# A change to a kernel

A Trainium2 kernel in raw Bass. Each change is traced through the code before it is run; then its result is given, and at the end why.

## The inputs

From the reference program:

~~~python
D_MODEL = 1024
BATCH = 1
SEQ = 512
DEPTH = 1
GRID_W = 64
N_MEM = 256
EPS = 1e-6
Q_BLOCK = 128
NA_HEADS = 8
NA_HEAD_DIM = 64
NA_WIN_R = 8
NA_WIN_C = 16
MLA_HEADS = 8
MLA_NOPE = 64
MLA_ROPE = 32
MLA_V = 64
MLA_Q_RANK = 384
MLA_KV_RANK = 256
ROPE_BASE = 10000.0
MEM_HEADS = 4
MEM_HEAD_DIM = 128
N_EXPERTS = 16
EC_FACTOR = 2
EXPERT_FF = 1024
NA_W = NA_HEADS * NA_HEAD_DIM
MLA_W = MLA_HEADS * MLA_V
MEM_W = MEM_HEADS * MEM_HEAD_DIM
N_BRANCH = 3
IN_SIZES = [NA_W, NA_W, NA_W, MLA_Q_RANK, MLA_KV_RANK, MLA_ROPE, MEM_W, N_BRANCH * D_MODEL]
IN_COLS = int(sum(IN_SIZES))
IN_SPLITS = [int(v) for v in np.cumsum(IN_SIZES)[:-1]]
kernel_name = 'hybrid_na_mla_mem_ec_block'
_drawn_inputs = setup_inputs
def setup_inputs(seed: int = 0) -> dict:
    key = jax.random.key(seed)
    ks = jax.random.split(key, 24)
    L = DEPTH
    nrm = lambda k, shape: jax.random.normal(k, shape, jnp.float32)
    w = lambda k, shape, fan_in: nrm(k, shape) * (fan_in ** -0.5)
    gain = lambda k, shape: 1.0 + 0.05 * nrm(k, shape)
    return {
        'x': nrm(ks[0], (BATCH, SEQ, D_MODEL)),
        'mem': nrm(ks[1], (BATCH, N_MEM, D_MODEL)),
        'g_mix': gain(ks[2], (L, D_MODEL)),
        'w_in': w(ks[3], (L, D_MODEL, IN_COLS), D_MODEL),
        'na_rpb': 0.1 * nrm(ks[4], (L, NA_HEADS, 2 * NA_WIN_R - 1, 2 * NA_WIN_C - 1)),
        'mla_q_norm': gain(ks[5], (L, MLA_Q_RANK)),
        'w_mla_uq': w(ks[6], (L, MLA_Q_RANK, MLA_HEADS * (MLA_NOPE + MLA_ROPE)), MLA_Q_RANK),
        'mla_kv_norm': gain(ks[7], (L, MLA_KV_RANK)),
        'w_mla_ukv': w(ks[8], (L, MLA_KV_RANK, MLA_HEADS * (MLA_NOPE + MLA_V)), MLA_KV_RANK),
        'g_mem': gain(ks[9], (L, D_MODEL)),
        'w_mem_kv': w(ks[10], (L, D_MODEL, 2 * MEM_W), D_MODEL),
        'w_o_na': w(ks[11], (L, NA_W, D_MODEL), NA_W),
        'w_o_mla': w(ks[12], (L, MLA_W, D_MODEL), MLA_W),
        'w_o_mem': w(ks[13], (L, MEM_W, D_MODEL), MEM_W),
        'w_out': w(ks[14], (L, D_MODEL, D_MODEL), D_MODEL),
        'g_ffn': gain(ks[15], (L, D_MODEL)),
        'w_router': w(ks[16], (L, D_MODEL, N_EXPERTS), D_MODEL),
        'b_router': 0.01 * nrm(ks[17], (L, N_EXPERTS)),
        'w_gate': w(ks[18], (L, N_EXPERTS, D_MODEL, EXPERT_FF), D_MODEL),
        'w_up': w(ks[19], (L, N_EXPERTS, D_MODEL, EXPERT_FF), D_MODEL),
        'w_down': w(ks[20], (L, N_EXPERTS, EXPERT_FF, D_MODEL), EXPERT_FF),
        'g_final': gain(ks[21], (D_MODEL,)),
    }
def setup_inputs(seed=0):
    import zlib
    import numpy as np
    out = dict(_drawn_inputs(seed))
    spreads = {}
    factors = {'g_mix': 3.988,
     'na_rpb': 4.811,
     'mla_q_norm': 8.0,
     'mla_kv_norm': 8.0,
     'g_mem': 7.014,
     'b_router': 64.0,
     'g_ffn': 8.0}
    for name, (base, spread) in spreads.items():
        noise = np.random.default_rng([zlib.crc32(name.encode()), seed]).standard_normal(out[name].shape)
        drawn = base * np.exp(spread * noise) if base else spread * noise
        out[name] = __import__('jax').numpy.asarray(drawn.astype(out[name].dtype))
    for name, factor in factors.items():
        out[name] = (out[name] * factor).astype(out[name].dtype)
    return out
~~~

## The kernel

This version passes the check below. Parts that the changes do not touch are left out, as marked.

~~~python
from contextlib import ExitStack
import numpy as np
import concourse.bass as bass
from concourse import mybir
F32 = mybir.dt.float32
F32R = mybir.dt.float32r
U32 = mybir.dt.uint32
ACT = mybir.ActivationFunctionType
ALU = mybir.AluOpType
AX = mybir.AxisListType
P = 128
D = 1024
S = 512
GRID_W = 64
ROWS = S // GRID_W
N_MEM = 256
EPS = 1e-6
NA_HEADS, NA_DIM = 8, 64
WIN_R, WIN_C = 8, 16
MLA_HEADS, NOPE, ROPE, MLA_V = 8, 64, 32, 64
Q_RANK, KV_RANK = 384, 256
ROPE_BASE = 10000.0
MEM_HEADS, MEM_DIM = 4, 128
N_EXP, FF = 16, 1024
CAP = 2 * S // N_EXP
NA_W = NA_HEADS * NA_DIM
MEM_W = MEM_HEADS * MEM_DIM
MLA_QK = NOPE + ROPE
KB = D // P
TB = S // P
MB = N_MEM // P
PAIRS = N_EXP // 2
HALF = D // 2
C_Q, C_K, C_V = 0, NA_W, 2 * NA_W
C_CQ = 3 * NA_W
C_CKV = C_CQ + Q_RANK
C_KR = C_CKV + KV_RANK
C_QM = C_KR + ROPE
C_GATE = C_QM + MEM_W
MASKED = -1.0e30
QUARTERS = 4
NORM_PARTS = 8
LOWEST = -3.0e38
G_MIX, G_MEM, G_Q, G_KV, G_FFN = 0, KB, 2 * KB, 2 * KB + 3, 2 * KB + 5
GAIN_ROWS = 3 * KB + 5
COLS_PER_TILE = P // ROWS
RPB_R, RPB_C = 2 * WIN_R - 1, 2 * WIN_C - 1
TOEP_U = 3 * COLS_PER_TILE
RPB_PITCH, RPB_PAD = 64, 16
RPB_BUF = ROWS * NA_HEADS * ROWS * RPB_PITCH
SLOT_FIRST, SLOT_PREV, SLOT_MID, SLOT_NEXT, SLOT_LAST = range(5)
SLOTS = [(SLOT_FIRST, 0, True, False), (SLOT_PREV, -1, True, False), (SLOT_MID, 0, True, True),
         (SLOT_NEXT, 1, False, True), (SLOT_LAST, 0, False, True)]
def key_tiles(qb):
    return list(range(max(qb - 1, 0), min(qb + 1, TB - 1) + 1))
def table_slots(qb):
    if qb == 0:
        return SLOT_FIRST, SLOT_NEXT - SLOT_FIRST, 2
    if qb == TB - 1:
        return SLOT_PREV, SLOT_LAST - SLOT_PREV, 2
    return SLOT_PREV, 1, 3
def plan():
    jobs, steps = [], []
    def job(src, c0, n, kb):
        jobs.append((src, c0, n, kb))
        return len(jobs) - 1
    def tile(kind, args, j=None):
        steps.append(("tile", kind, args, j, 0))
    def pieces(kind, args, j, n_k, n):
        cuts = list(range(0, n_k, n))
        return ([[("part", kind, args, j, k, k + n)] for k in cuts[:-1]]
                + [[("tile", kind, args, j, cuts[-1])]])
    def weave(phase, numbers, fillers):
        n = 0
        for i, u in enumerate(numbers):
            steps.append(("unit", u, phase))
            end = len(fillers) * (i + 1) // len(numbers)
            for f in fillers[n:end]:
                steps.extend(f)
            n = end
    steps += [("rms", "mem"), ("split", 0, 0, QUARTERS)]
    for kb in range(KB):
        tile("memT", (kb,))
    steps += [("split", 1, 0, QUARTERS), ("rms", "x")]
    for c in range(2):
        j = job("mem_kv", 256 * c, 256, KB)
        for i in range(2):
            tile("kmem", (2 * c + i, i), j)
        steps.append(("end", j))
    for c in range(2):
        j = job("mem_kv", MEM_W + 256 * c, 256, KB)
        for m in range(MB):
            tile("vmem", (m, c), j)
            for kb in range(2):
                tile("nT", (2 * (MB * c + m) + kb,))
        steps.append(("end", j))
    for kind, c0 in (("qna", C_Q), ("kna", C_K)):
        for c in range(2):
            j = job("in", c0 + 256 * c, 256, KB)
            for i in range(2):
                tile(kind, (2 * c + i, i), j)
            steps.append(("end", j))
    for c in range(2):
        j = job("in", C_V + 256 * c, 256, KB)
        for t in range(TB):
            tile("vna", (t, c), j)
        steps.append(("end", j))
    na, mem, mla = (FIRST_UNIT[b] for b in ("na", "mem", "mla"))
    woven = []
    for kind, c0, i0, n in (("cq", C_CQ, 0, 1), ("cq", C_CQ + P, 1, 2), ("ckv", C_CKV, 0, 2)):
        j = job("in", c0, P * n, KB)
        for i in range(n):
            if (kind, i) == ("ckv", 1):
                woven.append([("tile", "ssq", ("q",), None, 0)])
                norm_q = len(woven) + 1
            woven += pieces(kind, (i0 + i, i), j, KB, 2)
        woven[-1].append(("end", j))
    j = job("in", C_KR - NOPE, MLA_QK, KB)
    woven += pieces("kpe", (), j, KB, 2)
    woven[-1].append(("end", j))
    woven.append([("tile", "ssq", ("kv",), None, 0)])
    norm_kv = len(woven) + 1
    j = job("in", C_QM, 256, KB)
    for i in range(2):
        woven += pieces("qmem", (i, i), j, KB, 2)
    woven[-1].append(("end", j))
    for n in range(NORM_PARTS + 3):
        woven[norm_q + n // 2].append(("norm", "q", n))
    for n in range(NORM_PARTS + 2):
        woven[norm_kv + n // 2].append(("norm", "kv", n))
    weave(0, range(na, mem), woven)
    j = job("in", C_QM + 256, 256, KB)
    woven = []
    for i in range(2):
        woven += pieces("qmem", (2 + i, i), j, KB, 2)
    woven[-1].append(("end", j))
    weave(0, range(mem, mem + TB), woven)
    weave(0, range(mem + TB, mla), [[("rope_load",)], [], [("rotate_key",)], []])
    j = job("uq", 0, 4 * MLA_QK, Q_RANK // P)
    j_kv = job("ukv", 0, 1024, KV_RANK // P)
    weave(0, range(mla, mla + DRAIN), [[("latent", 0, 3)]] + [[("tile", "uq", (i, i), j, 0)] for i in range(3)] + [[]])
    steps.append(("latent", 3, 5))
    tile("uq", (3, 3), j)
    steps.append(("end", j))
    j = job("uq", 4 * MLA_QK, 4 * MLA_QK, Q_RANK // P)
    for i in range(3):
        tile("uk", (i,), j_kv)
    for i in range(4):
        tile("uq", (4 + i, i), j)
        tile("uk", (3 + i,), j_kv)
    tile("uk", (7,), j_kv)
    woven = [[("tile", "vmla", (t,), j_kv, 0)] for t in range(TB)]
    woven[-1] += [("end", j_kv), ("end", j)]
    weave(1, range(mla, mla + COPY_LAG), woven)
    weave(1, range(mla + COPY_LAG, len(UNITS) + DRAIN), [])
    for n, (br, wo) in enumerate(((0, "o_na"), (2, "o_mem"), (1, "o_mla"))):
        for half in range(2):
            j = job(wo, 512 * half, 512, 4)
            for i in range(4):
                tile("o", (br, i), j)
            steps.append(("end", j))
            for c in range(2):
                j = job("in", C_GATE + br * D + 512 * half + 256 * c, 256, KB)
                for i in range(2):
                    tile("gate", (n, 4 * half + 2 * c + i, i), j)
                steps.append(("end", j))
    for c in range(4):
        j = job("out", 256 * c, 256, KB)
        for t in range(TB):
            tile("out", (t, c), j)
        steps.append(("end", j))
        for kb in range(2 * c - 4, 2 * c - 2):
            if kb >= 0:
                steps.append(("route", kb))
        for kb in range(2 * c - 2, 2 * c):
            if kb >= 0:
                steps.append(("turn_h", kb))
    for kb in (4, 5):
        steps.append(("route", kb))
    for kb in (6, 7):
        steps.append(("turn_h", kb))
    for kb in (6, 7):
        steps.append(("route", kb))
    ordered, queued = [], []
    for n, st in enumerate(steps):
        if st[0] == "end":
            ordered += queued
            queued = []
            if st[1] + 2 < len(jobs):
                if any(later[0] == "unit" for later in steps[n + 1:n + 3]):
                    queued = [("split", st[1] + 2, q, q + 1) for q in range(QUARTERS)]
                else:
                    ordered.append(("split", st[1] + 2, 0, QUARTERS))
            continue
        if queued and (st[0] == "latent" or st[0] in ("tile", "part") and st[3] == queued[0][1]):
            ordered += queued
            queued = []
        ordered.append(st)
        if queued and st[0] == "unit":
            ordered.append(queued.pop(0))
    steps = ordered
    return jobs, steps
def units_of(branch):
    if branch == "mem":
        return [(branch, g, qb, None) for g in range(2) for qb in range(TB)]
    return [(branch, g, qb, hp) for g in range(4) for qb in range(TB) for hp in range(2)]
UNITS, FIRST_UNIT, GROUPS = [], {}, []
for _br in ("na", "mem", "mla"):
    FIRST_UNIT[_br] = len(UNITS)
    UNITS += units_of(_br)
    _n = 4 if _br == "mem" else 8
    GROUPS += [(_br, g, u, u + _n) for g, u in enumerate(range(FIRST_UNIT[_br], len(UNITS), _n))]
NORM_LAG, TURN_LAG, COPY_LAG, VALUE_LAG, OUT_LAG = 1, 2, 3, 4, 5
DRAIN = OUT_LAG
PHASES = [(0, FIRST_UNIT["mla"]), (FIRST_UNIT["mla"], len(UNITS))]
def unit_at(step, lag=0):
    _, i, phase = step
    first, end = PHASES[phase]
    return i - lag if first <= i - lag < end else None
def group_ending(step, lag):
    u = unit_at(step, lag)
    return next((n for n, g in enumerate(GROUPS) if u is not None and g[3] - 1 == u), None)
def copier(u):
    return int(u % 4 == 3)
def copies_until(u, which):
    return sum(copier(v) == which for v in range(u))
def group_of(u):
    return next(n for n, g in enumerate(GROUPS) if g[2] <= u < g[3])
def width_of(branch, qb):
    return P * len(key_tiles(qb)) if branch == "na" else S
def build(nc, ins, out):
    jobs, steps = plan()
    n_jobs = len(jobs)
    acc_of, part_acc, y_acc, bank_of = {}, {}, {}, {}
    n_acc = 0
    banks = [0, 1, 2]
    open_tile, open_y = None, None
    for n, st in enumerate(steps):
        if st[0] in ("tile", "part"):
            if st[4] == 0:
                open_tile = (banks.pop(0), [])
            open_tile[1].append(n)
            if st[0] == "tile":
                acc_of[n] = n_acc
                part_acc.update((m, n_acc) for m in open_tile[1])
                bank_of[n_acc] = open_tile[0]
                banks.append(open_tile[0])
                n_acc += 1
        elif st[0] == "unit" and unit_at(st, VALUE_LAG) is not None:
            u = unit_at(st, VALUE_LAG)
            br, _, qb, hp = UNITS[u]
            if br == "mem":
                if qb == TB - 1:
                    y_acc[group_of(u)] = n_acc
# ... lines 255 to 267 left out
    def uses_until(b, n):
        return sum(bank_of[a] == b for a in range(n))
    acc_at = {}
    for n, st in enumerate(steps):
        if st[0] == "tile":
            acc_at[(st[1],) + st[2]] = acc_of[n]
    job_end = {st[3]: acc_of[n] + 1 for n, st in enumerate(steps) if st[0] == "tile" and st[3] is not None}
    last_gate = max(a for k, a in acc_at.items() if k[0] == "gate")
    n_phase = [y_acc[5] + 2, y_acc[9] + 1]
    with ExitStack() as ctx:
        base = -(-nc.sbuf_base // 64) * 64
        def at(name, shape, off, dt=F32):
            return nc.alloc_sbuf_tensor_at(name, shape, dt, offset=base + off)
        K = 1024
# ... lines 282 to 308 left out
        ckv_lo = at("ckv_lo", [P, 2, S], 184 * K, F32R)
        q_mla = at("q_mla", [MLA_QK, MLA_HEADS, S], 120 * K)
        k_mla = at("k_mla", [MLA_QK, MLA_HEADS, S], 140 * K)
        v_mla = at("v_mla", [P, TB, MLA_HEADS * MLA_V], 112 * K)
        rope_cs = at("rope_cs", [MLA_QK, 2, S], 136 * K)
        probs = [at(f"probs{i}", [P, S], (200 + 2 * i) * K) for i in range(3)]
        square = [at(f"square{i}", [P, S], (148 + 2 * i) * K) for i in range(3)]
        rope_a = at("rope_a", [MLA_QK, S], 112 * K)
        rope_b = at("rope_b", [MLA_QK, S], 114 * K)
        y_hi, y_lo = {}, {}
        for g in range(4):
# ... lines 320 to 337 left out
        R = 176 * K
# ... lines 339 to 361 left out
        SM = 206 * K
# ... lines 363 to 373 left out
        bank = [ctx.enter_context(nc.psum_tensor(f"bank{i}", [P, 512], F32)) for i in range(8)]
        ACC, SC, TR = bank[0:3], bank[3:6], bank[6:8]
        rpb_rows = nc.dram_tensor("rpb_rows", (ROWS, NA_HEADS * ROWS, RPB_PITCH), F32, kind="Internal").ap()
        hn_rows = nc.dram_tensor("hn_rows", (S, D), F32, kind="Internal").ap()
        def sem(name):
            return ctx.enter_context(nc.semaphore(name))
        gains_in, rpb_zeroed, rpb_in, toep_in = (sem(x) for x in ("gains_in", "rpb_zeroed", "rpb_in", "toep_in"))
        mem_in = [sem(f"mem_in{m}") for m in range(MB)]
        x_in = [sem(f"x_in{t}") for t in range(TB)]
        rope_in, bias_in, resid_in, route_in = (sem(x) for x in ("rope_in", "bias_in", "resid_in", "route_in"))
        raw_in = [sem(f"raw_in{i}") for i in range(2)]
        w_hi_ready, w_lo_ready = sem("w_hi_ready"), sem("w_lo_ready")
# ... lines 386 to 391 left out
        sq_ready, latent_hi = sem("sq_ready"), sem("latent_hi")
        latent_ready, rope_ready, kpe_spread = sem("latent_ready"), sem("rope_ready"), sem("kpe_spread")
        score_done, max_done, exp_done, p_ready, t_done = (sem(x) for x in ("score_done", "max_done", "exp_done", "p_ready", "t_done"))
        pt_done = [sem("pt_done_act"), sem("pt_done_dve")]
        silu_ready, gate_used, merged_hi, merged_lo = sem("silu_ready"), sem("gate_used"), sem("merged_hi"), sem("merged_lo")
        dve_seq = sem("dve_seq")
# ... lines 398 to 408 left out
        fin_g_in, fin_sq, fin_root, fin_inv, fin_ready, out_done = (sem(x) for x in ("fin_g_in", "fin_sq", "fin_root", "fin_inv", "fin_ready", "out_done"))
        w_src = {"in": ins["w_in"][0], "mem_kv": ins["w_mem_kv"][0], "uq": ins["w_mla_uq"][0],
                 "ukv": ins["w_mla_ukv"][0], "o_na": ins["w_o_na"][0], "o_mla": ins["w_o_mla"][0],
                 "o_mem": ins["w_o_mem"][0], "out": ins["w_out"][0]}
# ... lines 413 to 415 left out
        def job_shape(j):
            return jobs[j][3], jobs[j][2]
        def w_view(t, j):
            kb, n = job_shape(j)
            return t[:, 0:kb * n].rearrange("p (k n) -> p k n", k=kb)
        def wait_read(eng, n):
            for b in range(3):
                if uses_until(b, n) > 0:
                    eng.wait_ge(acc_free[b], uses_until(b, n))
        def wait_tile_read(eng, a):
            eng.wait_ge(acc_free[bank_of[a]], use_of[a] + 1)
        def wait_acc_bank(eng, a):
            if use_of[a] > 0:
                eng.wait_ge(acc_free[bank_of[a]], use_of[a])
        def quarters(j, q, end):
            n = jobs[j][2] * jobs[j][3] // QUARTERS
            return slice(n * q, n * end)
        def y_part(parts, br, g, hp):
            return parts[{"na": 0, "mla": 1, "mem": 2}[br], 2 * g + hp if br == "mem" else g]
        def probs_out(eng, u, which):
            br, _, qb, hp = UNITS[u]
            g = group_of(u)
            eng.wait_ge(t_done, u + 1)
            first = next(v for v in range(GROUPS[g][2], GROUPS[g][3]) if copier(v) == which)
            if u == first and GROUPS[g][:2] == ("mla", 0):
                eng.wait_ge(acc_done, acc_at["vmla", TB - 1] + 1)
            elif u == first and g >= 2:
                eng.wait_ge(acc_done, y_acc[g - 2] + (2 if GROUPS[g - 2][0] == "mem" else 1))
            buf = probs_t[g % 2]
            cols = slice(P * qb, P * qb + P)
            if br == "mem":
                dst = buf[:, :, 0:2, cols]
                src = TR[u % 2][:].rearrange("p (a b n) -> p a b n", a=2, b=2)
# ... lines 449 to 456 left out
        def tok_banks(t):
            return (bank[2], bank[3]) if t % 2 == 0 else (bank[6], bank[7])
        block = ctx.enter_context(nc.Block())
        @block.sync
        def _(sp):
            def load_job(j):
                src, c0, n, kb = jobs[j]
                if j >= 2:
                    sp.wait_ge(w_lo_ready, QUARTERS * (j - 1))
                sp.dma_start(w_view(w_raw[j % 2], j),
                             w_src[src][:, c0:c0 + n].rearrange("(k p) n -> p k n", p=P)).then_inc(raw_in[j % 2], 16)
            for m in range(MB):
                sp.dma_start(mem_tok[:, m, :], ins["mem"][0, P * m:P * m + P, :]).then_inc(mem_in[m], 16)
            load_job(0)
            for row, name, n in ((G_MIX, "g_mix", KB), (G_MEM, "g_mem", KB), (G_Q, "mla_q_norm", 3),
# ... lines 472 to 499 left out
            def load_gate_up(e, i, c):
                src = ins[("w_gate", "w_up")[c // 2]][0, e, (c % 2) * 512:(c % 2 + 1) * 512, :]
                sp.dma_start(gu_w[i][c][:], src.rearrange("(k p) n -> p k n", p=P)).then_inc(gu_in[i][c], 16)
            def load_down(e, c):
                src = ins["w_down"][0, e, c * 512:(c + 1) * 512, :]
                sp.dma_start(down_w[c][:], src.rearrange("(k p) n -> p k n", p=P)).then_inc(down_in[c], 16)
# ... lines 506 to 519 left out
            def next_gate_up(j, i, m):
                sp.wait_ge(chunk_used, 6 * j + (3 * i - 5 + m))
                load_gate_up(2 * j + i, i, 2 * m)
                sp.wait_ge((gate_mm, up_mm)[m], 2 * j + (i - 1))
                load_gate_up(2 * j + i, i, 2 * m + 1)
            def next_down(j, i):
                sp.wait_ge(chunk_used, 6 * j + 3 * i)
                load_down(2 * j + i, 0)
                sp.wait_ge(down_mm, 2 * j + i)
                load_down(2 * j + i, 1)
# ... lines 530 to 550 left out
        def _(pool):
# ... lines 552 to 578 left out
            pool.wait_ge(rope_ready, 1)
            pool.wait_ge(exp_done, FIRST_UNIT["mla"])
            pool.wait_ge(acc_done, n_phase[0])
            for h in range(MLA_HEADS):
                pool.tensor_copy(k_mla[NOPE:MLA_QK, h, :], k_pe[NOPE:MLA_QK, :]).then_inc(kpe_spread, 1)
            pool.wait_ge(gate_used, 3 * KB)
            pool.iota(tok_int[:], pattern=[[1, S]], base=0, channel_multiplier=0).then_inc(pool_seq, 1)
# ... lines 586 to 595 left out
        def _(act):
            def split_hi(j, q, end):
                if q == 0:
                    act.wait_ge(raw_in[j % 2], 16 * (j // 2 + 1))
                    if j >= 2:
                        act.wait_ge(acc_done, job_end[j - 2])
                part = quarters(j, q, end)
                act.activation(w_hi[j % 2][:, part], w_raw[j % 2][:, part], ACT.Copy).then_inc(w_hi_ready, end - q)
            def root_table(n):
                act.activation(stat[:, 61 + n:62 + n], eps_col[:], ACT.Sqrt)
            def rms(which):
                tok, loaded, s0, cnt = (mem_tok, mem_in, 0, MB) if which == "mem" else (x_tok, x_in, MB, TB)
                for t in range(cnt):
                    act.wait_ge(loaded[t], 16)
                    if s0 + t > 0:
                        act.wait_ge(sumsq_done, s0 + t)
                    act.activation(junk[:], tok[:, t, :], ACT.Square, accum_out=stat[:, s0 + t:s0 + t + 1]).then_inc(sumsq_done, 1)
                act.wait_ge(sumsq_done, s0 + cnt)
                act.activation(stat[:, 8 + s0:8 + s0 + cnt], stat[:, s0:s0 + cnt], ACT.Sqrt, scale=1.0 / D, bias=eps_col[:]).then_inc(root_done, 1)
            act.wait_ge(const_ready, 2)
            root_table(0)
            act.wait_ge(zeros_ready, 1)
            act.dma_start(rpb_rows.rearrange("a b n -> (a b n)").rearrange("(p n) -> p n", p=P), rpb_zeros[:]).then_inc(rpb_zeroed, 16)
            n_hi = n_copy = n_out = n_gate = 0
            n_units = 0
            for n, st in enumerate(steps):
                if st[0] == "split":
                    split_hi(*st[1:])
                    continue
                if st[0] == "rms":
                    rms(st[1])
                    continue
                if st[0] == "rope_load":
                    act.wait_ge(max_done, FIRST_UNIT["mem"])
                    act.dma_start(rope_cs[NOPE:MLA_QK, 0, :], ins["rope_cos"]).then_inc(rope_in, 16)
                    act.dma_start(rope_cs[NOPE:MLA_QK, 1, :], ins["rope_sin"]).then_inc(rope_in, 16)
                    continue
                if st[0] == "latent":
                    act.wait_ge(latent_ready, 5)
                    act.wait_ge(acc_done, y_acc[4] + 2 if st[1] == 0 else n_phase[0])
                    for i in range(st[1], st[2]):
                        dst, src = (cq_hi[:, i, :], c_q[:, i, :]) if i < 3 else (ckv_hi[:, i - 3, :], c_kv[:, i - 3, :])
                        act.activation(dst, src, ACT.Copy).then_inc(latent_hi, 1)
                    continue
                if st[0] in ("route", "part", "rotate_key", "norm"):
                    continue
                if st[0] == "turn_h":
                    kb = st[1]
                    act.wait_ge(hnt_ps, kb + 1)
                    if kb >= 2:
                        act.wait_ge(routed, kb - 1)
                    act.activation(hn_t[kb % 2][:], TR[kb % 2][:], ACT.Copy, scale=gain_t[:, G_FFN + kb:G_FFN + kb + 1]).then_inc(hnt_ready, 1)
                    continue
                if st[0] == "unit":
                    u = unit_at(st, COPY_LAG)
                    if u is not None and copier(u) == 0:
                        probs_out(act, u, 0)
                    u = unit_at(st)
                    if u is not None:
                        br, _, qb, _ = UNITS[u]
                        act.wait_ge(max_done, u + 1)
                        if u >= 3:
                            act.wait_ge(t_done, u - 2)
                        w = width_of(br, qb)
                        src = probs[u % 3] if br == "na" else SC[u % 3]
                        if br == "mem":
                            for hp in range(2):
                                part = slice(256 * hp, 256 * hp + 256)
# ... lines 664 to 670 left out
                    if g is not None:
                        br = GROUPS[g][0]
                        for hp in range(2 if br == "mem" else 1):
                            a = y_acc[g] + hp
                            act.wait_ge(acc_done, a + 1)
# ... lines 676 to 692 left out
                if (kind, args) == ("vmla", (0,)):
                    wait_read(act, acc_at["uq", MLA_HEADS - 1, 3] + 1)
                act.wait_ge(acc_done, a + 1)
                if kind in ("memT", "nT"):
# ... lines 697 to 712 left out
                elif kind == "vna":
                    t, c = args
                    act.wait_ge(table_ready, 1)
                    act.activation(v_na[:, t, 256 * c:256 * c + 256], ps[:, 0:256], ACT.Copy).then_inc(acc_free[bank_of[a]], 1)
                elif kind == "qmem":
                    act.activation(q_mem[:, args[0], :], ps[:], ACT.Copy, scale=MEM_DIM ** -0.5).then_inc(acc_free[bank_of[a]], 1)
                elif kind in ("cq", "ckv"):
                    i = args[0]
                    if kind == "ckv":
                        act.wait_ge(acc_done, acc_at["ssq", "q"] + 1)
                    act.activation(square[i][:], ps[:], ACT.Square).then_inc(sq_ready, 1)
                    dst = c_q if kind == "cq" else c_kv
                    act.activation(dst[:, i, :], ps[:], ACT.Copy).then_inc(acc_free[bank_of[a]], 1)
                elif kind == "ssq":
                    width = Q_RANK if args[0] == "q" else KV_RANK
                    if args[0] == "kv":
                        act.wait_ge(latent_ready, 3)
                    act.activation(rms_root[:], ps[:], ACT.Sqrt, scale=1.0 / width, bias=eps_col[:]).then_inc(acc_free[bank_of[a]], 1)
                elif kind == "kpe":
                    act.activation(k_pe[NOPE:MLA_QK, :], ps[NOPE:MLA_QK, :], ACT.Copy, scale=MLA_QK ** -0.5).then_inc(acc_free[bank_of[a]], 1)
                elif kind == "uq":
                    act.activation(q_mla[0:NOPE, args[0], :], ps[0:NOPE, :], ACT.Copy).then_inc(hi_done, 1)
                    n_hi += 1
                elif kind == "uk":
                    act.activation(k_mla[0:NOPE, args[0], :], ps[0:NOPE, :], ACT.Copy, scale=MLA_QK ** -0.5).then_inc(acc_free[bank_of[a]], 1)
                elif kind == "vmla":
                    act.activation(v_mla[:, args[0], :], ps[:], ACT.Copy).then_inc(acc_free[bank_of[a]], 1)
# ... lines 740 to 779 left out
        def _(pe):
# ... lines 781 to 783 left out
            def passes(n_k, ps, lhs, rhs, k0=0, end=None):
                for k in range(k0, n_k if end is None else end):
                    (l_hi, l_lo), (r_hi, r_lo) = lhs(k), rhs(k)
                    pe.matmul(ps, l_hi, r_hi, start=(k == 0), stop=False)
                    pe.matmul(ps, l_hi, r_lo, start=False, stop=False)
                    last = pe.matmul(ps, l_lo, r_hi, start=False, stop=(k == n_k - 1))
                if end is None:
                    last.then_inc(acc_done, 1)
            def scores(u):
# ... lines 793 to 796 left out
                if br == "na":
                    kts = key_tiles(qb)
                    part = slice(NA_DIM * hp, NA_DIM * hp + NA_DIM)
                    pe.matmul(SC[u % 3][:, 0:P * len(kts)], q_na[part, g, rows], k_na[part, g, P * kts[0]:P * (kts[-1] + 1)],
                              start=True, stop=True).then_inc(score_done, 1)
                elif br == "mem":
                    for h in range(2):
                        last = pe.matmul(SC[u % 3][:, 256 * h:256 * h + 256], q_mem[:, 2 * g + h, rows], k_mem[:, 2 * g + h, :],
# ... lines 805 to 809 left out
            def turn(u):
                pe.wait_ge(p_ready, u + 1)
                if u >= 2:
                    pe.wait_ge(pt_done[copier(u - 2)], copies_until(u - 1, copier(u - 2)))
                for j in range(width_of(UNITS[u][0], UNITS[u][2]) // P):
                    last = pe.transpose(TR[u % 2][:, P * j:P * j + P], probs[u % 3][:, P * j:P * j + P], ident[:])
                last.then_inc(t_done, 1)
            def values(u):
                br, g, qb, hp = UNITS[u]
                n = group_of(u)
                if br == "mem" and qb < TB - 1 or hp == 0:
                    return
                for which in range(2):
                    pe.wait_ge(pt_done[which], copies_until(u + 1, which))
                buf = probs_t[n % 2]
                a = y_acc[n]
                if br == "mem":
                    for hp in range(2):
                        wait_acc_bank(pe, a + hp)
# ... lines 829 to 839 left out
                for j, kt in enumerate(kts):
                    for hp in range(2):
                        c0 = P * g + 64 * hp
                        last = pe.matmul(ps[64 * hp:64 * hp + 64, cols], v[:, kt, c0:c0 + 64], buf[:, hp, j, cols],
                                         start=(j == 0), stop=(j == len(kts) - 1))
                if qb == TB - 1:
                    last.then_inc(acc_done, 1)
            for n, st in enumerate(steps):
                if st[0] in ("split", "rms", "latent", "rotate_key", "norm", "rope_load"):
                    continue
                if st[0] == "turn_h":
# ... lines 851 to 858 left out
                if st[0] == "route":
# ... lines 860 to 863 left out
                    continue
                if st[0] == "unit":
                    u = unit_at(st)
                    if u is not None:
                        if u == FIRST_UNIT["na"]:
                            wait_read(pe, acc_at["vna", TB - 1, 1] + 1)
                            pe.wait_ge(table_ready, 1)
                        if u == FIRST_UNIT["mem"]:
                            wait_tile_read(pe, acc_at["qmem", 1, 1])
                        if u == FIRST_UNIT["mem"] + TB:
                            wait_tile_read(pe, acc_at["qmem", 3, 1])
                        if u == FIRST_UNIT["mla"]:
                            pe.wait_ge(kpe_spread, MLA_HEADS)
                        if u >= FIRST_UNIT["mla"] and u == GROUPS[group_of(u)][2]:
                            h = 2 * UNITS[u][1] + 1
                            wait_read(pe, max(acc_at["uq", h, h % 4], acc_at["uk", h]) + 1)
                        scores(u)
                    u = unit_at(st, TURN_LAG)
# ... lines 882 to 893 left out
                if j is not None:
                    pe.wait_ge(w_lo_ready, QUARTERS * (j + 1))
                    wh, wl = w_view(w_hi[j % 2], j), w_view(w_lo[j % 2], j)
                def w_cols(c0, c):
                    return lambda k: (wh[:, k, c0:c0 + c], wl[:, k, c0:c0 + c])
                if kind in ("memT", "nT"):
                    kb, = args
# ... lines 901 to 905 left out
                    continue
                if kind == "ssq":
                    cnt = 3 if args[0] == "q" else 2
                    pe.wait_ge(sq_ready, 3 if args[0] == "q" else 5)
                    for i in range(cnt):
                        last = pe.matmul(ps[:], ones[:], square[i][:], start=(i == 0), stop=(i == cnt - 1))
                    last.then_inc(acc_done, 1)
                    continue
                nt = lambda k: (nt_hi[:, k, :], nt_lo[:, k, :])
                if (kind, args) == ("kmem", (0, 0)):
                    wait_read(pe, acc_at["memT", KB - 1] + 1)
                if (kind, args) == ("qna", (0, 0)):
                    wait_read(pe, acc_at["nT", KB - 1] + 1)
                if kind == "kmem":
                    passes(KB, ps[:, 0:N_MEM], w_cols(P * args[1], P), lambda k: (memt_hi[:, k, :], memt_lo[:, k, :]))
                elif kind == "vmem":
                    m = args[0]
                    passes(KB, ps[:, 0:256], lambda k: (memt_hi[:, k, P * m:P * m + P], memt_lo[:, k, P * m:P * m + P]), w_cols(0, 256))
                elif kind in ("qna", "kna", "cq", "ckv", "qmem"):
                    passes(KB, ps[:], w_cols(P * args[1], P), nt, k0, end)
                elif kind == "gate":
                    passes(KB, ps[:], w_cols(P * args[2], P), nt)
                elif kind == "kpe":
                    passes(KB, ps[0:MLA_QK, :], w_cols(0, MLA_QK), nt, k0, end)
                elif kind == "vna":
                    t = args[0]
                    passes(KB, ps[:, 0:256], lambda k: (nt_hi[:, k, P * t:P * t + P], nt_lo[:, k, P * t:P * t + P]), w_cols(0, 256))
                elif kind == "uq":
                    pe.wait_ge(latent_ready, 8)
                    passes(3, ps[0:MLA_QK, :], w_cols(MLA_QK * args[1], MLA_QK), lambda k: (cq_hi[:, k, :], cq_lo[:, k, :]))
                elif kind == "uk":
                    pe.wait_ge(latent_ready, 10)
                    passes(2, ps[0:NOPE, :], w_cols((NOPE + MLA_V) * args[0], NOPE), lambda k: (ckv_hi[:, k, :], ckv_lo[:, k, :]))
                elif kind == "vmla":
                    t = args[0]
                    vh = wh.rearrange("p k (h c) -> p k h c", h=MLA_HEADS)[:, :, :, NOPE:NOPE + MLA_V]
                    vl = wl.rearrange("p k (h c) -> p k h c", h=MLA_HEADS)[:, :, :, NOPE:NOPE + MLA_V]
                    passes(2, ps[:], lambda k: (ckv_hi[:, k, P * t:P * t + P], ckv_lo[:, k, P * t:P * t + P]),
                           lambda k: (vh[:, k], vl[:, k]))
                elif kind == "o":
                    br, i = args
                    passes(4, ps[:], w_cols(P * i, P), lambda k: (y_hi[br, k][:], y_lo[br, k][:]))
                elif kind == "out":
                    t = args[0]
                    if args == (0, 0):
                        for k in range(KB):
                            pe.wait_ge(merged_lo, k + 1)
                            passes(KB, ps[:, 0:256], lambda k: (m_hi[:, k, 0:P], m_lo[:, k, 0:P]), w_cols(0, 256), k,
                                   k + 1 if k < KB - 1 else None)
                        continue
                    passes(KB, ps[:, 0:256], lambda k: (m_hi[:, k, P * t:P * t + P], m_lo[:, k, P * t:P * t + P]), w_cols(0, 256))
            wait_read(pe, n_acc)
            pe.wait_ge(logit_ready, 1)
            for t in range(TB):
                last = pe.transpose(bank[1][:, N_EXP * t:N_EXP * t + N_EXP], logit_t[:, P * t:P * t + P], ident[0:N_EXP, 0:N_EXP])
# ... lines 961 to 968 left out
            def turn_rows():
                for kb in range(KB):
                    last = pe.transpose(bank[6 + kb // 4][:, P * (kb % 4):P * (kb % 4) + P], xs_cur[:, P * kb:P * kb + P], ident[:])
                last.then_inc(xs_tr, 1)
            def send(e, tiles):
                for t in tiles:
                    if t == 0:
                        pe.wait_ge(y_ready, e + 1)
                    if t >= 2:
                        pe.wait_ge(summed, 2 * TB * e + 2 * (t - 1))
                    for hf in range(2):
                        rows = slice(CAP * hf, CAP * hf + CAP)
                        for part, y in enumerate((ye_hi, ye_lo)):
                            last = pe.matmul(tok_banks(t)[hf][:], one_hot[rows, P * t:P * t + P], y[rows, :],
                                             start=(part == 0), stop=(part == 1))
                    last.then_inc(comb_ps, 1)
# ... lines 985 to 1031 left out
        def _(dve):
            chain = [0]
            def link(ins_):
                chain[0] += 1
                ins_.then_inc(dve_seq, 1)
                dve.wait_ge(dve_seq, chain[0])
            def split_lo(j, q, end):
                dve.wait_ge(w_hi_ready, QUARTERS * j + end)
                part = quarters(j, q, end)
                dve.tensor_tensor(w_lo[j % 2][:, part], w_raw[j % 2][:, part],
                                  w_hi[j % 2][:, part].bitcast(F32), ALU.subtract).then_inc(w_lo_ready, end - q)
            def inverse(r):
                link(dve.reciprocal(r, r))
# ... lines 1045 to 1047 left out
            def scale_rows(which):
                tok, s0, cnt = (mem_tok, 0, MB) if which == "mem" else (x_tok, MB, TB)
                dve.wait_ge(root_done, 1 if which == "mem" else 2)
                inverse(stat[:, 8 + s0:8 + s0 + cnt])
                for t in range(cnt):
                    dve.tensor_scalar(tok[:, t, :], tok[:, t, :], stat[:, 8 + s0 + t:9 + s0 + t], None, ALU.mult).then_inc(xn_ready, 1)
            n_hi = n_gate = 0
            def minus_hi(dst, ps, hi):
                return dve.tensor_tensor(dst, ps, hi.bitcast(F32), ALU.subtract)
            def norm(which, n):
                a = acc_at["ssq", which]
                dve.wait_ge(acc_free[bank_of[a]], use_of[a] + 1)
                if n < NORM_PARTS:
                    w = S // NORM_PARTS
                    cols = slice(w * n, w * n + w)
                    link(dve.reciprocal(rms_root[:, cols], rms_root[:, cols]))
                    return
                c, g0 = (c_q, G_Q) if which == "q" else (c_kv, G_KV)
                i = n - NORM_PARTS
                dve.scalar_tensor_tensor(c[:, i, :], c[:, i, :], gain_t[:, g0 + i:g0 + i + 1], rms_root[:],
                                         ALU.mult, ALU.mult).then_inc(latent_ready, 1)
            def rotate(dst, src, cos, sin):
                swap = [16 * (q // 16) + (q % 16 + 8) % 16 for q in range(32)]
                rows = slice(NOPE, MLA_QK)
                link(dve.stream_shuffle(rope_b[rows, :], src, swap))
                link(dve.tensor_tensor(rope_b[rows, :], rope_b[rows, :], sin, ALU.mult))
                link(dve.tensor_tensor(rope_a[rows, :], src, cos, ALU.mult))
                return dve.tensor_tensor(dst, rope_a[rows, :], rope_b[rows, :], ALU.add)
            for n, st in enumerate(steps):
                if st[0] in ("route", "turn_h", "part", "rope_load"):
                    continue
                if st[0] == "split":
                    split_lo(*st[1:])
                    continue
                if st[0] == "rms":
                    scale_rows(st[1])
                    continue
                if st[0] == "latent":
                    for i in range(st[1], st[2]):
                        dve.wait_ge(latent_hi, i + 1)
                        dst, hi, src = ((cq_lo, cq_hi, c_q), (ckv_lo, ckv_hi, c_kv))[i // 3]
                        k = i % 3
                        dve.tensor_tensor(dst[:, k, :], src[:, k, :], hi[:, k, :].bitcast(F32), ALU.subtract).then_inc(latent_ready, 1)
                    continue
                if st[0] == "norm":
                    norm(*st[1:])
                    continue
                if st[0] == "rotate_key":
                    dve.wait_ge(rope_in, 32)
                    dve.wait_ge(acc_free[bank_of[acc_at["kpe",]]], use_of[acc_at["kpe",]] + 1)
                    rotate(k_pe[NOPE:MLA_QK, :], k_pe[NOPE:MLA_QK, :], rope_cs[NOPE:MLA_QK, 0, :], rope_cs[NOPE:MLA_QK, 1, :]).then_inc(rope_ready, 1)
                    dve.wait_ge(rope_ready, 1)
                    continue
                if st[0] == "unit":
                    u = unit_at(st, COPY_LAG)
                    if u is not None and copier(u) == 1:
                        probs_out(dve, u, 1)
                    u = unit_at(st)
                    if u is not None:
                        br, g, qb, hp = UNITS[u]
                        dve.wait_ge(score_done, u + 1)
                        m = soft_m[:, u % 4, :]
                        if br == "na":
                            if u >= 3:
                                dve.wait_ge(t_done, u - 2)
                            s0, ds, ns = table_slots(qb)
                            w = P * ns
                            bias = table[:, 2 * g + hp, s0:s0 + ds * (ns - 1) + 1:ds, :]
                            link(dve.tensor_tensor(probs[u % 3][:, 0:w].rearrange("p (a b) -> p a b", a=ns),
                                                   SC[u % 3][:, 0:w].rearrange("p (a b) -> p a b", a=ns), bias, ALU.add))
                            dve.tensor_reduce(m[:, 0:1], probs[u % 3][:, 0:w], AX.X, ALU.max, negate=True).then_inc(max_done, 1)
                        elif br == "mem":
                            dve.tensor_reduce(m, SC[u % 3][:].rearrange("p (a b) -> p a b", a=2), AX.X, ALU.max, negate=True).then_inc(max_done, 1)
                        else:
                            dve.tensor_reduce(m[:, 0:1], SC[u % 3][:], AX.X, ALU.max, negate=True).then_inc(max_done, 1)
                    u = unit_at(st, NORM_LAG)
                    if u is not None:
                        br, _, qb, _ = UNITS[u]
                        dve.wait_ge(exp_done, u + 1)
                        nh = 2 if br == "mem" else 1
                        link(dve.reciprocal(soft_r[:, u % 4, 0:nh], soft_s[:, u % 4, 0:nh]))
                        for hp in range(nh):
                            part = slice(256 * hp, 256 * hp + 256) if nh == 2 else slice(0, width_of(br, qb))
                            last = dve.tensor_scalar(probs[u % 3][:, part], probs[u % 3][:, part], soft_r[:, u % 4, hp:hp + 1], None, ALU.mult)
                        last.then_inc(p_ready, 1)
                    g = group_ending(st, OUT_LAG)
                    if g is not None:
                        br = GROUPS[g][0]
                        for hp in range(2 if br == "mem" else 1):
                            a = y_acc[g] + hp
                            n_hi += 1
                            dve.wait_ge(hi_done, n_hi)
                            minus_hi(y_part(y_lo, br, GROUPS[g][1], hp)[:], ACC[bank_of[a]][:], y_part(y_hi, br, GROUPS[g][1], hp)[:]).then_inc(acc_free[bank_of[a]], 1)
                    continue
                kind, args = st[1], st[2]
                a = acc_of[n]
                ps = ACC[bank_of[a]]
                if kind in ("memT", "nT"):
                    kb, = args
                    n_hi += 1
                    dve.wait_ge(hi_done, n_hi)
                    if kind == "memT":
                        dst, src, hi, g0 = memt_lo[:, kb, :], ps[:, 0:N_MEM], memt_hi[:, kb, :], G_MEM
                    else:
                        dst, src, hi, g0 = nt_lo[:, kb, :], ps[:], nt_hi[:, kb, :], G_MIX
                    dve.scalar_tensor_tensor(dst, src, gain_t[:, g0 + kb:g0 + kb + 1], hi.bitcast(F32),
                                             ALU.mult, ALU.subtract).then_inc(acc_free[bank_of[a]], 1)
                elif kind == "uq":
                    n_hi += 1
                    dve.wait_ge(hi_done, n_hi)
                    rotate(q_mla[NOPE:MLA_QK, args[0], :], ps[NOPE:MLA_QK, :], rope_cs[NOPE:MLA_QK, 0, :],
                           rope_cs[NOPE:MLA_QK, 1, :]).then_inc(acc_free[bank_of[a]], 1)
                    dve.wait_ge(acc_free[bank_of[a]], use_of[a] + 1)
                elif kind == "gate":
                    br_n, d, _ = args
                    i = n_gate % 4
                    dve.wait_ge(acc_free[bank_of[a]], use_of[a] + 1)
                    if br_n == 0:
                        dve.tensor_tensor(merged[:, d, :], branch_o[i][:], gate_s[n_gate % 2][:], ALU.mult).then_inc(gate_used, 1)
                    else:
                        link(dve.tensor_tensor(branch_o[i][:], branch_o[i][:], gate_s[n_gate % 2][:], ALU.mult))
                        dve.tensor_tensor(merged[:, d, :], merged[:, d, :], branch_o[i][:], ALU.add).then_inc(gate_used, 1)
                    n_gate += 1
                    dve.wait_ge(gate_used, n_gate)
                    if br_n == 2:
                        dve.wait_ge(merged_hi, d + 1)
                        dve.tensor_tensor(m_lo[:, d, :], merged[:, d, :], m_hi[:, d, :].bitcast(F32), ALU.subtract).then_inc(merged_lo, 1)
                elif kind == "out":
                    t, c = args
                    dve.wait_ge(acc_done, a + 1)
                    dve.wait_ge(resid_in, 16 * TB)
                    cols = slice(256 * c, 256 * c + 256)
                    dve.tensor_tensor(h_tok[:, t, cols], ps[:, 0:256], h_tok[:, t, cols], ALU.add).then_inc(acc_free[bank_of[a]], 1)
            dve.wait_ge(hsq_done, 4 * TB)
            dve.tensor_reduce(stat[:, 16:16 + TB], h_part[:], AX.X, ALU.add).then_inc(hsum_ready, 1)
# ... lines 1183 to 1216 left out
            def gained_rows():
                for b in range(2):
                    g4 = gain_t[:, G_FFN + 4 * b:G_FFN + 4 * b + 4].unsqueeze(2).broadcast_to([P, 4, P])
                    last = dve.tensor_tensor(xs_t[:, 4 * b:4 * b + 4, :], bank[6 + b][:].rearrange("p (k n) -> p k n", k=4), g4, ALU.mult)
                last.then_inc(xs_t_ready, 1)
            def add_rows(e):
                for t in range(TB):
                    dve.wait_ge(comb_ps, TB * e + (t + 1))
                    for hf in range(2):
                        cols = slice(HALF * hf, HALF * hf + HALF)
                        dve.tensor_tensor(h_tok[:, t, cols], tok_banks(t)[hf][:], h_tok[:, t, cols], ALU.add).then_inc(summed, 1)
# ... lines 1228 to 1257 left out
INPUTS = ["x", "mem", "g_mix", "w_in", "na_rpb", "mla_q_norm", "w_mla_uq", "mla_kv_norm", "w_mla_ukv", "g_mem",
# ... lines 1259 to 1273 left out
def kernel(**inputs):
# ... lines 1275 to 1280 left out
    for name, a in given.items():
        arrays[f"in_{name}"] = a
        aps[name] = nc.dram_tensor(f"in_{name}", a.shape, mybir.dt.from_np(a.dtype), kind="ExternalInput").ap()
    out = nc.dram_tensor("out", (1, S, D), F32, kind="ExternalOutput").ap()
# ... lines 1285 to 1287 left out
~~~

## The check

Each version is built for the chip and then run in the instruction-level simulator with its race detector on. The run must end, and the outputs must be finite and agree with the reference within bounds. A version can fail by a data race, a semaphore race, a deadlock, NaN or inf, wrong values, a read of memory that it has not written, or a refusal by the build. The simulator fills memory that was never written with NaN and refuses most reads of bytes that still belong to an earlier tile. The race detector takes semaphore waits and drains, with what follows from them, as order. Queue order serves between TensorE's matmuls and transposes, except in the row-tile case below; on another engine it does not order a compute instruction's write after an earlier compute instruction's read, whatever the distance. It also counts as data races, when nothing orders them, two engines on one PSUM bank and 32-partition quadrant, reads included; two matmuls from different row tiles of one tiling mode into one bank and quadrant; and two Pool instructions in which different Q7 cores both read or both write the same 16 partitions, the cores being counted from each operand's start partition. A wait on an engine's compute instruction covers its earlier compute instructions. Most reads of SBUF or PSUM bytes last written under another tensor's name are refused, padding included.

## Change 1, to the kernel above

~~~diff
--- before.py
+++ after.py
@@ -107,39 +107,38 @@
         steps.append(("end", j))
     na, mem, mla = (FIRST_UNIT[b] for b in ("na", "mem", "mla"))
     woven = []
-    for kind, c0, i0, n in (("cq", C_CQ, 0, 1), ("cq", C_CQ + P, 1, 2), ("ckv", C_CKV, 0, 2)):
+    for kind, c0, i0, n in (("cq", C_CQ, 0, 1), ("cq", C_CQ + P, 1, 2), ("qmem", C_QM, 0, 2), ("qmem", C_QM + 256, 2, 2)):
         j = job("in", c0, P * n, KB)
         for i in range(n):
-            if (kind, i) == ("ckv", 1):
+            if (kind, i0 + i) == ("qmem", 1):
                 woven.append([("tile", "ssq", ("q",), None, 0)])
                 norm_q = len(woven) + 1
             woven += pieces(kind, (i0 + i, i), j, KB, 2)
         woven[-1].append(("end", j))
-    j = job("in", C_KR - NOPE, MLA_QK, KB)
-    woven += pieces("kpe", (), j, KB, 2)
-    woven[-1].append(("end", j))
-    woven.append([("tile", "ssq", ("kv",), None, 0)])
-    norm_kv = len(woven) + 1
-    j = job("in", C_QM, 256, KB)
-    for i in range(2):
-        woven += pieces("qmem", (i, i), j, KB, 2)
-    woven[-1].append(("end", j))
     for n in range(NORM_PARTS + 3):
-        woven[norm_q + n // 2].append(("norm", "q", n))
-    for n in range(NORM_PARTS + 2):
-        woven[norm_kv + n // 2].append(("norm", "kv", n))
+        woven[norm_q + n].append(("norm", "q", n))
     weave(0, range(na, mem), woven)
-    j = job("in", C_QM + 256, 256, KB)
+    j = job("in", C_CKV, 256, KB)
     woven = []
     for i in range(2):
-        woven += pieces("qmem", (2 + i, i), j, KB, 2)
+        woven += pieces("ckv", (i, i), j, KB, 2)
     woven[-1].append(("end", j))
-    weave(0, range(mem, mem + TB), woven)
-    weave(0, range(mem + TB, mla), [[("rope_load",)], [], [("rotate_key",)], []])
+    woven[2].append(("rope_load",))
+    weave(0, range(mem, mla), woven)
+    j_k = job("in", C_KR - NOPE, MLA_QK, KB)
     j = job("uq", 0, 4 * MLA_QK, Q_RANK // P)
     j_kv = job("ukv", 0, 1024, KV_RANK // P)
-    weave(0, range(mla, mla + DRAIN), [[("latent", 0, 3)]] + [[("tile", "uq", (i, i), j, 0)] for i in range(3)] + [[]])
+    norms = [("norm", "kv", n) for n in range(NORM_PARTS + 2)]
+    weave(0, range(mla, mla + DRAIN), [
+        [("tile", "ssq", ("kv",), None, 0), ("latent", 0, 3)],
+        norms[:3],
+        [("tile", "uq", (0, 0), j, 0)] + norms[3:5],
+        [("tile", "uq", (1, 1), j, 0)] + norms[5:8],
+        [("tile", "uq", (2, 2), j, 0)] + norms[8:]])
     steps.append(("latent", 3, 5))
+    tile("kpe", (), j_k)
+    steps.append(("end", j_k))
+    steps.append(("rotate_key",))
     tile("uq", (3, 3), j)
     steps.append(("end", j))
     j = job("uq", 4 * MLA_QK, 4 * MLA_QK, Q_RANK // P)
@@ -187,7 +186,7 @@
             ordered += queued
             queued = []
             if st[1] + 2 < len(jobs):
-                if any(later[0] == "unit" for later in steps[n + 1:n + 3]):
+                if any(later[0] == "unit" for later in steps[n + 1:n + 6]):
                     queued = [("split", st[1] + 2, q, q + 1) for q in range(QUARTERS)]
                 else:
                     ordered.append(("split", st[1] + 2, 0, QUARTERS))
@@ -631,7 +630,7 @@
                     act.dma_start(rope_cs[NOPE:MLA_QK, 1, :], ins["rope_sin"]).then_inc(rope_in, 16)
                     continue
                 if st[0] == "latent":
-                    act.wait_ge(latent_ready, 5)
+                    act.wait_ge(latent_ready, 3 if st[1] == 0 else 8)
                     act.wait_ge(acc_done, y_acc[4] + 2 if st[1] == 0 else n_phase[0])
                     for i in range(st[1], st[2]):
                         dst, src = (cq_hi[:, i, :], c_q[:, i, :]) if i < 3 else (ckv_hi[:, i - 3, :], c_kv[:, i - 3, :])
@@ -931,7 +930,7 @@
                     t = args[0]
                     passes(KB, ps[:, 0:256], lambda k: (nt_hi[:, k, P * t:P * t + P], nt_lo[:, k, P * t:P * t + P]), w_cols(0, 256))
                 elif kind == "uq":
-                    pe.wait_ge(latent_ready, 8)
+                    pe.wait_ge(latent_ready, 6)
                     passes(3, ps[0:MLA_QK, :], w_cols(MLA_QK * args[1], MLA_QK), lambda k: (cq_hi[:, k, :], cq_lo[:, k, :]))
                 elif kind == "uk":
                     pe.wait_ge(latent_ready, 10)
@@ -1093,7 +1092,6 @@
                     norm(*st[1:])
                     continue
                 if st[0] == "rotate_key":
-                    dve.wait_ge(rope_in, 32)
                     dve.wait_ge(acc_free[bank_of[acc_at["kpe",]]], use_of[acc_at["kpe",]] + 1)
                     rotate(k_pe[NOPE:MLA_QK, :], k_pe[NOPE:MLA_QK, :], rope_cs[NOPE:MLA_QK, 0, :], rope_cs[NOPE:MLA_QK, 1, :]).then_inc(rope_ready, 1)
                     dve.wait_ge(rope_ready, 1)
@@ -1153,6 +1151,8 @@
                     dve.scalar_tensor_tensor(dst, src, gain_t[:, g0 + kb:g0 + kb + 1], hi.bitcast(F32),
                                              ALU.mult, ALU.subtract).then_inc(acc_free[bank_of[a]], 1)
                 elif kind == "uq":
+                    if args[0] == 0:
+                        dve.wait_ge(rope_in, 32)
                     n_hi += 1
                     dve.wait_ge(hi_done, n_hi)
                     rotate(q_mla[NOPE:MLA_QK, args[0], :], ps[NOPE:MLA_QK, :], rope_cs[NOPE:MLA_QK, 0, :],
~~~

### Trace

1. The hunks, in order.
   - Plan: qmem moves into the na weave. ckv and `rope_load` move to the mem weave. ssq kv, its norms, kpe and `rotate_key` move to the drain or just after it. `norm_q`, the job order, ACC banks, `square`, `rms_root` and `c_kv` are touched.
   - Queue lookahead goes from 2 steps to 5 (`steps[n + 1:n + 6]`).
   - ACT `latent` waits for 3 or 8 on `latent_ready`.
   - PE `uq` waits for 6 on it.
   - DVE `rope_in` wait leaves `rotate_key` and goes to `uq` 0.

2. Indices in the na weave. `pieces(..., KB, 2)` gives 4 entries a tile. The cq tiles take 0–11 and qmem 0 takes 12–15. The test `(kind, i0 + i) == ("qmem", 1)` holds once, so ssq q is 16 and `norm_q` = 18. qmem 1 is 17–20, qmem 2 is 21–24, qmem 3 is 25–28, so there are 29 entries. `woven[norm_q + n]` for n = 0..10 reaches 28, the last one. 29 entries over 32 units give at most one per unit. The ssq stands between whole tiles, so no part is split by it. The first norm comes after ssq in every stream, and DVE also waits `acc_free` for that tile.

3. Does the job order still match the split order? Call the first cq job A: qmem are A+2 and A+3, ckv A+4, kr A+5, uq A+6, ukv A+7. The ends come as A, A+1, ..., A+4, A+5 (kpe), A+6, so the splits of A+2..A+8 are emitted in order, and `w_lo_ready >= QUARTERS * (j + 1)` means what it meant. uq 0–2 use A+6 before kpe uses A+5. A+6 was split on the end of A+4, and its buffer has ckv's parity, guarded by `job_end[j - 2]`. A+5 keeps the other buffer until kpe, after which A+7 is split. SP loads A+7 once `w_lo_ready` is 4·(A+6), that is, once split A+5 is done. No cycle.

4. Is a queued split emitted too late anywhere? The end of ckv is followed by unit 40, so A+6 is queued. One quarter follows unit 40, then ssq, then `latent` flushes the other three, before uq 0 after unit 42. A+5 is queued at woven[28] and drained after units 32–35. For the wider lookahead, after the first vna end come four tiles and an end, no unit, so it splits at once. After kpe's end come `rotate_key`, uq 3, an end and two uk, no unit either. The pair of ends in the phase-1 weave behaves as with the shorter window. Closed.

5. `latent_ready` by count. DVE issues q norms (1–3), cq_lo (4–6), kv norms (7–8), ckv_lo (9–10). ACT `latent 0` needs 3, meaning all of `c_q` is scaled. PE `uq` needs 6, meaning the cq_lo are written, and each followed `latent_hi`, so cq_hi too. ACT `latent 3` needs 8, both c_kv norms. PE `uk` needs 10. All increments come from DVE in its order, so no other increment can meet a wait. The ssq kv overwrite of `rms_root` waits `latent_ready` 3, which covers the last q norm's read.

6. The kv norms. `norms` has 10 entries, cut as 3, 2, 3 and 2: 0–2, 3–4, 5–7, 8–9. All of them precede `("latent", 3, 5)`. Reciprocals are linked. Does ACT `latent 3` block anything DVE needs for norm 9? DVE's uq 2 needs `hi_done` from ACT's uq 2, which ACT issues earlier. No cycle.

7. ACC banks around the drain. Suppose ckv 1 holds Z during steps 36–39, while na group 3 left X and ckv 0 left Y. At step 39 the mem group 0 values need two banks while Z is open, and exactly two are free. X is evacuated at step 36 (OUT_LAG), Y after unit 35. The lines doing this allocation are partly left out; the free count suffices. Then ssq kv takes a bank released at step 40, where ACT and DVE drain group 0 before the filler. At step 43 mem group 1 takes two more, whose earlier tenants are ckv 1 and ssq, both read by ACT already. uq 1 follows uq 0's bank after DVE's rotation; uq 2 and kpe reuse the group 1 banks, drained at step 44 before the filler. Every wait refers to earlier steps. acc numbers follow PE's order, since values at unit 39 finish before ckv 1's last part.

8. `square` and `rms_root` live longer. `square` at 148K–154K lies inside `k_mla` (140K–156K). Can `k_mla` be written while ssq kv still reads? uk evacuations are on ACT after its ssq wait on `acc_done`. Pool's copies wait `rope_ready`, which follows DVE's wait on kpe's `acc_free`, which follows ACT's ssq. Ordered. ckv's Square still waits for ssq q on `acc_done`. The addresses of `rms_root`, `c_kv`, `q_mem` and `k_pe` are in left-out lines. `rms_root` is now live up to step 44 while cq_hi is written; an overlap cannot be shown or excluded there.

9. `rope_load` runs after unit 34 instead of 36. It keeps `max_done >= 32`, which follows all na bias reads and all na score matmuls. Values of unit 31 come at step 35, so only a `v_na` overlap with 136K–140K would matter; that address is left out, and the explicit wait names only the maxima.

10. Who reads `rope_cs` first now? DVE uq 0 rotates first, after the new `dve.wait_ge(rope_in, 32)`, the full count of two DMAs. By the Trainium skill's DMA page only the full increment says the data landed, and 32 is the total of both. `rotate_key` comes later on DVE, so the wait covers it. Its in-place k_pe read is ordered by kpe's `acc_free`. The shared `rope_a`/`rope_b` are safe: uq ends in a wait on its own `acc_free`, `rotate_key` in one on `rope_ready`.

11. qmem timing: unit 32 waits for tile (1, 1) and unit 36 for (3, 1); both keys exist from `(i0 + i, i)`, and all four are evacuated by ACT before unit 32's step. kpe as one `tile` has k0 = 0 and uses `nt_hi`/`nt_lo`, which must last until the gate tiles anyway. `kpe_spread` is still awaited before scores of unit 40.

12. Weighing. No printed line gives a race, cycle or wrong count. The riskiest access is the DVE kv norms reading `rms_root` and `c_kv` while cq is already split; it closes on DVE's own `acc_free` wait for the ssq tile in `norm`. The remaining risk is an overlap at an unprinted address. The forecast is a pass.

Verdict before the run: it passes the check (chance of passing: 79 in 100).

### Result

The version passed the check.

## Why change 1 passed

A near version failed with a data race:

~~~text
RaceCondition: Single-core race (core 0)
READ(rope_cs_84) without proper synchronization with prior op WRITE(rope_cs_84) that updates rope_in to 32, but this READ only waited on rope_in >= 0. The prior op is SDMA packets on HWDGE queue of Activation (qActDynamicHW) engines 0,1,2,3,4,5,6,7,8,9,10,11,12,13,14,15 (#2 on engine 0).
Prior Instruction I-907 : ACT DMACopy out=[dt.float32@rope_cs_84_set+66048:[[1024, 32], [1, 512]]] in=[dt.float32@in_rope_sin_set:[[512, 32], [1, 512]]] queue=qActDynamicHW mode=Copy oob_is_err=True cce_op=AluOpType.bypass single_packet=False ant_dge_precooked=True  update:S[rope_in]+=16
[cut]
~~~

From that version to this one:

~~~diff
--- before.py
+++ after.py
@@ -1093,5 +1093,4 @@
                     continue
                 if st[0] == "rotate_key":
-                    dve.wait_ge(rope_in, 32)
                     dve.wait_ge(acc_free[bank_of[acc_at["kpe",]]], use_of[acc_at["kpe",]] + 1)
                     rotate(k_pe[NOPE:MLA_QK, :], k_pe[NOPE:MLA_QK, :], rope_cs[NOPE:MLA_QK, 0, :], rope_cs[NOPE:MLA_QK, 1, :]).then_inc(rope_ready, 1)
@@ -1153,4 +1152,6 @@
                                              ALU.mult, ALU.subtract).then_inc(acc_free[bank_of[a]], 1)
                 elif kind == "uq":
+                    if args[0] == 0:
+                        dve.wait_ge(rope_in, 32)
                     n_hi += 1
                     dve.wait_ge(hi_done, n_hi)
~~~

The change moves the key rotation behind the first query tiles, so the first reader of `rope_cs` on DVE is no longer `rotate_key`. The plan keeps the first query tile, `("tile", "uq", (0, 0), j, 0)`, in the drain weave and now has `steps.append(("rotate_key",))` only after kpe. DVE's `uq` branch calls `rotate(q_mla[NOPE:MLA_QK, args[0], :], ...)` with both halves of `rope_cs`, which ACT fills by two DMAs, each incrementing `rope_in` by 16.

The line that holds is `dve.wait_ge(rope_in, 32)` under `if args[0] == 0:`. It stands before the first rotation, and a wait covers everything DVE issues after it, so the later uq tiles and `rotate_key` need none of their own.

The near version kept that wait in `rotate_key`. Its message reports a read of `rope_cs` that "only waited on rope_in >= 0" against the sine DMA, I-907. The reading instruction is cut off; likely it is uq 0's multiplication by `sin`, the first reader of that half. The deciding rule comes from the skill's DMA page: only the full count says the data has landed, and two DMAs of 16 make 32.

The counts on `latent_ready` also hold: 3 q norms, 6 after cq_lo, 8 after the kv norms, 10 after ckv_lo.

On a chip. No chip run of this version is shown, and a pass in the simulator leaves that open.

The trace in hindsight. The forecast was right. Step 10 decided it: it asked who reads `rope_cs` first and closed on the new wait. Step 12 instead names the `rms_root` and `c_kv` reads as riskiest; the near version's run shows the `rope_cs` read to be the exposed one.

Step 3 holds: A+7 is split on the end of A+5 (kpe) and A+8 on the end of A+6 (uq 3), in the order it gives.

Steps 7, 8 and 9 rested partly on left-out lines: bank allocation for the value tiles, and the addresses of `rms_root`, `c_kv` and `v_na`. The pass settles those doubts for the simulator only.

To carry over. When a reordering gives a DMA-loaded buffer a new first reader on an engine, check that the wait for the full DMA count stands before that reader, not before the old one.
